# A change to a kernel

A Trainium2 kernel in raw Bass. Each change is traced through the code before it is run; then its result is given, and at the end why.

## The inputs

From the reference program:

~~~python
D_MODEL = 1024
BATCH = 1
SEQ = 1024
DEPTH = 1
DEC_BATCH = 8
DEC_SEQ = 4
PAST_LEN = 256
PAGE_SIZE = 128
SSM_WIDTH = D_MODEL // 2
SSM_GROUP_CH = 16
N_SSM_GROUPS = SSM_WIDTH // SSM_GROUP_CH
SSM_STATE = 64
HEAD_DIM = 64
HEADS_PER_GROUP = D_MODEL // 256
WINDOWS = (128, 512, 2048)
DILATIONS = (1, 4, 16)
N_ATTN_GROUPS = len(WINDOWS)
ATTN_QKV_WIDTH = N_ATTN_GROUPS * HEADS_PER_GROUP * HEAD_DIM
ATTN_OUT_WIDTH = HEADS_PER_GROUP * HEAD_DIM
IN_PROJ_WIDTH = SSM_WIDTH + 3 * ATTN_QKV_WIDTH
N_EXPERT_GROUPS = 4
EXPERTS_PER_GROUP = 8
N_EXPERTS = N_EXPERT_GROUPS * EXPERTS_PER_GROUP
TOP_K_IN_GROUP = 2
EXPERT_FF = D_MODEL // 4
RMS_EPS = 1e-6
NEG_INF = -1e30
kernel_name = "hybrid_s5_dilated_attn_hmoe_step"
~~~

The reference program's inputs, by name, type and shape:

~~~text
x_prompt: float32 [1, 1024, 1024]
x_sample: float32 [8, 4, 1024]
cache_k_w128: float32 [1, 8, 128, 4, 64]
cache_v_w128: float32 [1, 8, 128, 4, 64]
cache_k_w512: float32 [1, 8, 256, 4, 64]
cache_v_w512: float32 [1, 8, 256, 4, 64]
cache_k_w2048: float32 [1, 8, 256, 4, 64]
cache_v_w2048: float32 [1, 8, 256, 4, 64]
state_ssm_re: float32 [1, 8, 32, 64]
state_ssm_im: float32 [1, 8, 32, 64]
c_prompt: float32 [1, 1024]
c_sample: float32 [8, 1024]
w_ada: float32 [1, 1024, 6144]
b_ada: float32 [1, 6144]
g_norm_mix: float32 [1, 1024]
g_norm_ffn: float32 [1, 1024]
g_final: float32 [1024]
w_in: float32 [1, 1024, 2816]
ssm_a_re: float32 [1, 32, 64]
ssm_a_im: float32 [1, 32, 64]
ssm_b_re: float32 [1, 32, 64, 16]
ssm_b_im: float32 [1, 32, 64, 16]
ssm_c_re: float32 [1, 32, 16, 64]
ssm_c_im: float32 [1, 32, 16, 64]
ssm_log_step: float32 [1, 32]
ssm_d: float32 [1, 512]
w_glu: float32 [1, 512, 512]
w_br_ssm: float32 [1, 512, 1024]
w_br_attn: float32 [1, 256, 1024]
w_mgate: float32 [1, 1024, 2048]
b_mgate: float32 [1, 2048]
w_out: float32 [1, 1024, 1024]
w_router_grp: float32 [1, 1024, 4]
b_router_grp: float32 [1, 4]
w_router_exp: float32 [1, 1024, 32]
b_router_exp: float32 [1, 32]
w_exp_gate: float32 [1, 32, 1024, 256]
w_exp_up: float32 [1, 32, 1024, 256]
w_exp_down: float32 [1, 32, 256, 1024]
~~~

## The kernel

This version passes the check below. Parts that the changes do not touch are left out, as marked.

~~~python
import math
from contextlib import ExitStack
import numpy as np
import concourse.bass as bass
from concourse import mybir
ALU = mybir.AluOpType
ACT = mybir.ActivationFunctionType
AX = mybir.AxisListType
F32 = mybir.dt.float32
I32 = mybir.dt.int32
U32 = mybir.dt.uint32
P = 128
D = 1024
KT = D // P
SEQ = 1024
DEC_B, DEC_T = 8, 4
NS = DEC_B * DEC_T
N = SEQ + NS
TT = SEQ // P
NT = TT + 1
CH = 3
CW = N // CH
HEADS, HD = 4, 64
GROUPS = 3
DIL = (1, 4, 16)
WIN = (128, 512, 2048)
PAST = 256
SSM_W, SSM_G, SSM_C, SSM_S = 512, 32, 16, 64
SP2 = SSM_G // 2
L = 8
# ... lines 31 to 43 left out
NEG = -1e30
RING = 4
WB = 256
def rows_of(t):
    return P if t < TT else NS
class Counted:
    def __init__(self, sem):
        self.sem, self.n = sem, 0
    def step(self, eng, ins):
        self.n += 1
        ins.then_inc(self.sem, 1)
        eng.wait_ge(self.sem, self.n)
def build(nc, I, O, scratch):
    ctx = ExitStack()
    with ctx:
        def sb(name, shape, dt=F32, stack=ctx):
            return stack.enter_context(nc.sbuf_tensor(name, shape, dt))
        front_sems = []
        def sem(name):
            if front_sems is not None:
                s = nc.alloc_semaphore(name)
                front_sems.append(s)
                return s
            return ctx.enter_context(nc.semaphore(name))
        ident = sb("ident", [P, P])
        band_mask = sb("band_mask", [P, 2 * P])
        pair_mask = sb("pair_mask", [P, P])
        dec_mask = [sb(f"dec_mask{g}", [P, (128, 256, 64)[g] + NS]) for g in range(GROUPS)]
# ... lines 72 to 74 left out
        q_new = sb("q_new", [P, 6, NS])
        k_new = sb("k_new", [P, 6, NS])
        v_new = sb("v_new", [NS, 3 * WB])
        h_t = sb("h_t", [P, KT * N])
        ring = sb("ring", [P, RING, KT * WB])
        u_rows = sb("u_rows", [P, SSM_G, L, SSM_C])
        big = sb("big", [P, 19584])
        q_t = big[:, 0:6336].rearrange("p (c n) -> p c n", c=6)
        k_t = big[:, 6336:12672].rearrange("p (c n) -> p c n", c=6)
        v_rows = big[:, 12672:18816].rearrange("p (g t c) -> p g t c", g=GROUPS, t=TT)
        ht3 = h_t[:, :].rearrange("p (k n) -> p k n", k=KT)
        psum = ctx.enter_context(nc.psum_tensor("psum", [P, 8, 512], F32))
        bank = [psum[:, i, :] for i in range(8)]
# ... lines 88 to 96 left out
        in_blk = [("q", b) for b in range(3)] + [("k", b) for b in range(3)] + [("v", b) for b in range(3)]
        order = ada_blk[:8]
# ... lines 99 to 104 left out
        U_AT = [max(n for n in range(len(order)) if n % RING == 2 + w) for w in range(2)]
        SQ = WB // 4
        def samples_product(out, w, k):
            for x in range(4):
                m = nc.tensor.matmul(out[NS * x:NS * x + NS, 0:SQ], ht3[:, k, SEQ:N], w[:, k, SQ * x:SQ * (x + 1)],
                                     start=(k == 0), stop=(k == KT - 1))
            return m
        def block_src(kind, b):
            w, c = (w_ada, b * WB) if kind == "ada" else (w_in, IN_COL[kind] + b * WB)
            return w[:, c:c + WB].rearrange("(k p) c -> p k c", p=P)
        units = [("x", t, hf) for t in range(NT) for hf in range(2)]
        first_unit, last_unit = {}, {}
# ... lines 117 to 131 stand in the diff
        s_unit, s_ev = sem("unit_in_psum"), {"dve": sem("unit_copied_dve"), "act": sem("unit_copied_act")}
        s_ada, s_ac, s_adt, s_modv = (sem("ada_block_in_psum"), sem("ada_block_copied"), sem("ada_rows_turned"),
                                      sem("modulation_ready"))
        s_ct, s_cv = sem("cond_transposed"), sem("cond_copied")
        s_sig, s_silu, s_ssq, s_ms, s_sqrt, s_xn = (sem("cond_sigmoid"), sem("cond_silu"), sem("square_sums"),
                                                     sem("mean_square"), sem("root_ready"), sem("x_normed"))
        s_hmd, s_hma = sem("channels_modulated_dve"), sem("channels_modulated_act")
# ... lines 139 to 141 left out
        s_ksl = sem("k_rows_stored")
        s_vin, s_vready, s_vout = sem("vector_bias_loaded"), sem("vectors_ready"), sem("vectors_stored")
        with ExitStack() as st:
            part = sb("ada_parts", [1 + DEC_B, 4, WB], stack=st)
            wide = sb("ada_wide", [P, WB], stack=st)
# ... lines 147 to 151 left out
            ssq = sb("ssq", [P, NT], stack=st)
            rstd = sb("rstd", [P, NT], stack=st)
            iq = sb("iq", [P, 256], I32, stack=st)
            ip = sb("ip", [P, 4], I32, stack=st)
            fq = sb("fq", [P, 4, 256], stack=st)
# ... lines 157 to 168 stand in the diff
                return bank[6 if paired(b) and b % 2 else 7][:, 0:WB]
            with nc.Block() as block:
                @block.sync
                def _(sp):
                    sp.dma_start(c_rows[0:1, :], I["c_prompt"]).then_inc(s_small, 16)
# ... lines 174 to 179 left out
                        sp.dma_start(xr[:, 4 * i:4 * i + 4, :],
                                     I["x_prompt"][0, 4 * i * P:4 * (i + 1) * P].rearrange("(t p) d -> p t d", p=P)).then_inc(s_xrow[i], 16)
                    sp.dma_start(xr[0:NS, TT, :], I["x_sample"].rearrange("b t d -> (b t) d")).then_inc(s_xrow[1], 16)
                    for n, blk in enumerate(order):
                        if n >= RING:
# ... lines 185 to 190 stand in the diff
                            sp.dma_start(ring[:, n % RING, :], w_ada[n * P:(n + 1) * P, 0:2 * D]).then_inc(s_w[n % RING], 16)
                            continue
                        sp.dma_start(ring[:, n % RING, :].rearrange("p (k c) -> p k c", k=KT),
                                     block_src(*blk)).then_inc(s_w[n % RING], 16)
                    for w in range(2):
                        kind, b = order[U_AT[w]]
                        assert kind == "ada" and U_AT[w] % RING == 2 + w
                        sp.wait_ge(s_ada, b + 1)
                        sp.dma_start(ring[:, 2 + w, :].rearrange("p (k c) -> p k c", k=KT), block_src("u", w)).then_inc(s_w[2 + w], 16)
                @block.gpsimd
                def _(pool):
# ... lines 202 to 205 left out
                    nc.gpsimd.iota(iq[:, :], pattern=[[1, 256]], base=0, channel_multiplier=0).then_inc(s_iota, 1)
                    nc.gpsimd.iota(ip[:, 0:1], pattern=[[0, 1]], base=0, channel_multiplier=1).then_inc(s_iota, 1)
                    pool.wait_ge(s_adt, 1)
                    pool.wait_ge(s_ssq, 2)
                    pool.dma_start(vec, I["b_ada"][0:1, 2 * D:6 * D].to_broadcast([1 + DEC_B, 4 * D])).then_inc(s_vin, 16)
                    pool.dma_start(g_vec, I["g_norm_ffn"][0:1, :].to_broadcast([1 + DEC_B, D])).then_inc(s_vin, 16)
                    def store_vector(v):
                        pool.wait_ge(s_vready, v + 1)
                        cols = slice(v * D, (v + 1) * D)
                        pool.dma_start(scratch["vector_p"][:, cols], vec[0:1, cols]).then_inc(s_vout, 16)
# ... lines 216 to 236 stand in the diff
                    pe.wait_ge(s_id, 1)
                    pe.wait_ge(s_small, 96)
                    pe.wait_ge(s_silu, 1)
                    for k in range(KT):
                        nc.tensor.transpose(bank[0][:, 16 * k:16 * k + 9], c_rows[:, k * P:(k + 1) * P],
                                            ident[0:9, 0:9])
                    nc.tensor.transpose(bank[0][:, 256:336], p_rows[:, :], ident[0:80, 0:80]).then_inc(s_ct, 1)
                    pe.wait_ge(s_cv, 2)
                    def ada(n, b):
                        pe.wait_ge(s_w[n % RING], 16 * (n // RING + 1))
                        w = ring[:, n % RING, :].rearrange("p (k c) -> p k c", k=KT)
                        pe.wait_ge(s_ac, b - 1 if paired(b) and b > 8 else b)
                        for k in range(KT):
                            m = nc.tensor.matmul(ada_bank(b)[32 * (k % 4):32 * (k % 4) + 32, :], c_t[:, k, :], w[:, k, :],
                                                 start=(k < 4), stop=(k >= 4))
                        m.then_inc(s_ada, 1)
                    def ada_channels(k):
                        pe.wait_ge(s_w[k % RING], 16 * (k // RING + 1))
                        for x in range(4):
                            m = nc.tensor.matmul(bank[7][32 * x:32 * x + 32, :], c_t[:, k, :], ring[:, k % RING, 512 * x:512 * (x + 1)],
                                                 start=(k == 0), stop=(k == KT - 1))
                        m.then_inc(s_ada, 1)
                    def turn_ada():
                        pe.wait_ge(s_ac, KT)
                        for i in range(4):
# ... lines 262 to 268 stand in the diff
                            pe.wait_ge(s_xn, t + 1)
                            for hf in range(2):
                                e = 2 * t + hf
                                bank_free(e)
                                r = rows_of(t)
                                for k in range(4):
                                    m = nc.tensor.transpose(bank[e % NB][:, k * P:k * P + r],
                                                            xr[0:r, t, (4 * hf + k) * P:(4 * hf + k + 1) * P],
                                                            ident[0:r, 0:r])
                                m.then_inc(s_unit, 1)
# ... lines 279 to 289 left out
                    def channel_ready(k):
                        if k % 2 == 0:
                            pe.wait_ge(s_hmd, 2 + k // 2)
                        else:
                            pe.wait_ge(s_hma, 1 + k // 2)
                    def turn_k(m0):
# ... lines 296 to 303 stand in the diff
                        for c in range(2):
# ... lines 305 to 332 stand in the diff
                                bank_free(e)
                                for k in range(KT):
                                    if t == TT:
                                        m = samples_product(bank[e % NB], w, k)
                                        continue
                                    m = nc.tensor.matmul(bank[e % NB][:, 0:WB], token_cols(b, t, ht3[:, k, :]), w[:, k, :],
                                                         start=(k == 0), stop=(k == KT - 1))
                                m.then_inc(s_unit, 1)
                                e += 1
                def copy_unit(e, u, eng, nceng):
                    kind, a, b = u
                    src = bank[e % NB]
                    s = s_ev[owner[e]]
                    dve = owner[e] == "dve"
                    def copy(dst, view):
# ... lines 348 to 357 stand in the diff
                    else:
                        copy(v_rows[:, a, b, :], src[:, 0:WB]).then_inc(s, 1)
                @block.scalar
                def _(act):
# ... lines 362 to 365 left out
                    for part, tiles in enumerate((range(4), range(4, NT))):
# ... lines 367 to 373 left out
                        cols = slice(tiles[0], tiles[-1] + 1)
                        nc.scalar.activation(rstd[:, cols], ssq[:, cols], ACT.Sqrt).then_inc(s_sqrt, 1)
                    for e, u in enumerate(units):
                        if u[0] != "x" and units[e - 1][0] == "x":
                            act.wait_ge(s_modv, 2)
                            act.wait_ge(s_ev["dve"], evac_count(2 * NT - 2))
                            act.wait_ge(s_ev["act"], evac_count(2 * NT - 1))
# ... lines 381 to 386 stand in the diff
                        if u[0] == "x":
                            _, t, hf = u
                            r = rows_of(t)
                            nc.scalar.activation(ht3[:, 4 * hf:4 * hf + 4, t * P:t * P + r],
                                                 bank[e % NB].rearrange("p (k n) -> p k n", k=4)[:, :, 0:r], ACT.Copy).then_inc(s_ev["act"], 1)
# ... lines 392 to 394 left out
                def _(dve):
# ... lines 396 to 405 left out
                    def copy_ada(b):
                        dve.wait_ge(s_ada, b + 1)
                        V.tensor_copy(wide[:, :], ada_bank(b)).then_inc(s_ac, 1)
                        dve.wait_ge(s_ac, b + 1)
                        for x in range(4):
                            m = V.tensor_copy(part[:, x, :], wide[32 * x:32 * x + 1 + DEC_B, :])
                        c.step(dve, m)
                        if b == 8:
                            dve.wait_ge(s_vin, 32)
                        cols = slice((b - 8) * WB, (b - 7) * WB)
                        c.step(dve, V.tensor_tensor(part[:, 0:2, :], part[:, 0:2, :], part[:, 2:4, :], ALU.add))
                        c.step(dve, V.tensor_tensor(part[:, 0, :], part[:, 0, :], part[:, 1, :], ALU.add))
                        c.step(dve, V.tensor_tensor(vec[:, cols], vec[:, cols], part[:, 0, :], ALU.add))
                        if 16 <= b < 20:
                            c.step(dve, V.scalar_tensor_tensor(out=vec[:, cols], in0=vec[:, cols], scalar=1.0,
                                                               in1=g_vec[:, (b - 16) * WB:(b - 15) * WB], op0=ALU.add, op1=ALU.mult))
                        if b % 4 == 3:
                            dve.sem_inc(s_vready, 1)
# ... lines 424 to 432 left out
                    def copy_turned(units_):
                        for e in units_:
                            if owner[e] != "dve":
                                continue
                            _, t, hf = units[e]
                            r = rows_of(t)
# ... lines 439 to 448 stand in the diff
                    dve.wait_ge(s_adt, 1)
                    turned_ada = bank[6].rearrange("p (c x q) -> p x c q", c=4, x=4)
                    for x in range(2):
                        m = V.tensor_tensor(mod_t[:, 4 * x:4 * x + 4, :], turned_ada[:, x, :, 0:9],
                                            prm_t[:, 4 * x:4 * x + 4].unsqueeze(2).to_broadcast([P, 4, 9]), ALU.add)
                    m.then_inc(s_modv, 1)
# ... lines 455 to 461 left out
                    dve.sem_inc(s_modv, 1)
                    dve.wait_ge(s_ev["act"], evac_count(2 * NT - 1))
                    dve.wait_ge(s_ev["dve"], evac_count(2 * NT - 2))
                    h_s = ht3[:, :, SEQ:N].rearrange("p k (b t) -> p k b t", t=DEC_T)
                    per_seq = [P, KT, DEC_B, DEC_T]
                    c.step(dve, V.tensor_tensor(h_s, h_s, gain1[:, :, 1:9].unsqueeze(3).to_broadcast(per_seq), ALU.mult))
                    V.tensor_tensor(h_s, h_s, mod_t[:, 0:8, 1:9].unsqueeze(3).to_broadcast(per_seq), ALU.add).then_inc(s_hmd, 1)
# ... lines 469 to 523 stand in the diff
                            copy_k(job_at[e])
                        if u[0] == "x" or owner[e] != "dve":
# ... lines 526 to 538 stand in the diff
        kb_before = [sum(nkb[:u]) for u in range(len(att) + 1)]
        NU = len(att)
        def place(rows, g, t):
            if g == 0:
                return rows[t * P:(t + 1) * P]
            if g == 1:
                return rows[512 * (t // 4) + t % 4:512 * (t // 4 + 1):4]
            return rows[t:SEQ:8]
        c_rows4 = big[:, 18816:19328].rearrange("p (a c) -> p a c", a=4)
        h_rows4 = big[:, 19328:19584].rearrange("p (a c) -> p a c", a=2)
# ... lines 549 to 558 left out
        ATT_UNITS = NU - U_UNITS
        s_uu, s_uc = sem("u_unit_in_psum"), sem("u_unit_copied")
        def wait_pt_copied(eng, x):
            eng.wait_ge(s_pta if x % 2 == 0 else s_ptd, x // 2 + 1)
        with ExitStack() as st:
# ... lines 564 to 570 left out
            with nc.Block() as block:
                @block.gpsimd
                def _(pool):
# ... lines 574 to 580 left out
                    for g in range(GROUPS):
                        for t in range(TT):
                            dst = O[f"pv{g}"][0, 0].rearrange("s h d -> s (h d)")
# ... lines 584 to 586 left out
                            elif g == 1:
                                if t < 4:
                                    continue
                                dst = dst.rearrange("(i r) c -> r i c", r=4)[t % 4]
                            else:
                                dst = dst.rearrange("(i r) c -> r i c", r=8)[t]
                            pool.dma_start(dst, v_rows[:, g, t, :]).then_inc(s_vst, 16)
                            total += 1
                        dst = O[f"sv{g}"][0].rearrange("b t h d -> (b t) (h d)")
                        pool.dma_start(dst, v_new[:, g * WB:(g + 1) * WB]).then_inc(s_vst, 16)
# ... lines 597 to 600 left out
                def _(pe):
                    def scores(u):
# ... lines 603 to 605 left out
                        for h in range(HEADS):
                            par, k2 = h % 2, h // 2
                            lo = HD * par
# ... lines 609 to 629 left out
                    def u_unit(i):
                        b, t = i // NT, i % NT
                        pe.wait_ge(s_w[2 + b], 16 * (U_AT[b] // RING + 2))
# ... lines 633 to 679 left out
                def _(dve):
                    V = nc.vector
                    for i in range(NU + 1):
# ... lines 683 to 698 left out
                        if i < U_UNITS:
# ... lines 700 to 705 left out
                            else:
                                V.tensor_copy(u_rows[:, 16 * b:16 * b + 16, t, :],
                                              bank[7][:, 0:WB].rearrange("p (g c) -> p g c", c=SSM_C)).then_inc(s_uc, 1)
# ... lines 709 to 717 left out
                def _(act):
                    A = nc.scalar
                    for i in range(NU + 2):
# ... lines 721 to 731 left out
                        if 1 <= i <= NU:
                            for x in range(kb_before[i - 1], kb_before[i]):
                                if x % 2 == 0:
# ... lines 735 to 737 left out
                                    A.activation(pt_sb[:, (i - 1) % 2, x - kb_before[i - 1], :, :],
                                                 bank[4].rearrange("p (s c) -> p s c", s=HEADS), ACT.Copy).then_inc(s_pta, 1)
                        if i >= 2:
                            u = i - 2
                            act.wait_ge(s_pv, u + 1)
                            A.activation(o_sb[:, u % OB, :, 0:HD], bank[6][:, 0:WB].rearrange("p (h d) -> p h d", h=HEADS),
                                         ACT.Copy).then_inc(s_o, 1)
                        if U_UNITS <= i < NU:
# ... lines 746 to 752 left out
                            act.dma_start(scratch["gates"][u // 3, :, u % 3 * CW:(u % 3 + 1) * CW], g_att[:, u % GB, :]).then_inc(s_gst[u % GB], 16)
                            if u == ATT_UNITS - 1:
                                act.dma_start(ring[:, 0, :].rearrange("p (k c) -> p k c", k=KT),
                                              I["w_mgate"][0][:, 2 * WB:3 * WB].rearrange("(k p) c -> p k c", p=P)).then_inc(s_gw[0], 16)
                @block.sync
                def _(sp):
# ... lines 759 to 763 left out
                    for u, (g, t) in enumerate(att):
# ... lines 765 to 770 left out
                        dst = place(scratch["att_rows"].rearrange("n g h d -> n g (h d)")[:, g, :], g, t)
# ... lines 772 to 838 left out
        with ExitStack() as st:
# ... lines 840 to 847 left out
            s2 = sb("s2", [P, 288], stack=st)
# ... lines 849 to 866 left out
            with nc.Block() as block:
                @block.sync
                def _(sp):
                    def load_cache(src, dst, s, g):
                        rows = src[0].rearrange("n s h d -> n s (h d)")
# ... lines 872 to 930 left out
                def _(pe):
                    T_ = nc.tensor
                    done = [ATT_UNITS]
# ... lines 934 to 959 left out
                    for g in range(GROUPS):
# ... lines 961 to 975 left out
                        for nn in range(DEC_B):
                            for h in range(HEADS):
                                hp, lo = h // 2, 64 * (h % 2)
                                T_.matmul(bank[2][h * NS:(h + 1) * NS, 0:DK[g]], q_z[lo:lo + 64, hp, nn * NS:(nn + 1) * NS],
                                          kv[lo:lo + 64, nn, hp, :], start=(nn == 0), stop=(nn == DEC_B - 1))
                        for h in range(HEADS):
                            hp, lo = h // 2, 64 * (h % 2)
# ... lines 983 to 1017 left out
                def _(dve):
# ... lines 1019 to 1168 left out
                    lo, tm = tot[0], tot[1]
# ... lines 1170 to 1195 left out
                def _(act):
                    A = nc.scalar
                    done = [ATT_UNITS]
# ... lines 1199 to 1264 left out
        with ExitStack() as st:
# ... lines 1266 to 1278 left out
            with nc.Block() as block:
                @block.sync
                def _(sp):
# ... lines 1282 to 1287 left out
                    for t in range(DEC_T):
                        src = scratch["u_new"].rearrange("(b t) (g c) -> t b g c", t=DEC_T, c=SSM_C)[t]
# ... lines 1290 to 1323 left out
                def _(act):
# ... lines 1325 to 1354 left out
                    for n in range(SP2):
# ... lines 1356 to 1358 left out
                        src = bank[6 + n % 2]
                        src = src[:, 0:272].rearrange("p (i c) -> p i c", i=2)
# ... lines 1361 to 1383 left out
                def _(pe):
# ... lines 1385 to 1410 left out
                    for i in range(8):
                        r, lo = i % 2, 64 * (i % 2)
# ... lines 1413 to 1460 left out
                    for q in range(4):
# ... lines 1462 to 1468 left out
                        for j in range(4):
                            n = 4 * q + j
                            for r in range(2):
                                lo = 64 * r
# ... lines 1473 to 1673 left out
        cap, first, over = (limits[:, i, :] for i in range(3))
# ... lines 1675 to 1700 left out
        def take(*shape):
            n = int(np.prod(shape))
            v = R[:, at[0]:at[0] + n]
            at[0] += n
            if len(shape) == 2:
                v = v.rearrange("p (a b) -> p a b", a=shape[0])
            if len(shape) == 3:
                v = v.rearrange("p (a b c) -> p a b c", a=shape[0], b=shape[1])
            return v
# ... lines 1710 to 1716 left out
        both, earlier = take(NT, NE), take(NT, NE)
# ... lines 1718 to 2529 left out
def kernel(**inputs):
# ... lines 2531 to 2541 left out
    for name, shape in _SCRATCH:
        scratch[name] = nc.dram_tensor("tmp_" + name, shape, F32).ap()
# ... lines 2544 to 2546 left out
~~~

## The check

Each version is built for the chip and then run in the instruction-level simulator with its race detector on. The run must end, and the outputs must be finite and agree with the reference within bounds. A version can fail by a data race, a semaphore race, a deadlock, NaN or inf, wrong values, a read of memory that it has not written, or a refusal by the build. The simulator fills memory that was never written with NaN and refuses most reads of bytes that still belong to an earlier tile. The race detector takes semaphore waits and drains, with what follows from them, as order. Queue order serves between TensorE's matmuls and transposes, except in the row-tile case below; on another engine it does not order a compute instruction's write after an earlier compute instruction's read, whatever the distance. It also counts as data races, when nothing orders them, two engines on one PSUM bank and 32-partition quadrant, reads included; two matmuls from different row tiles of one tiling mode into one bank and quadrant; and two Pool instructions in which different Q7 cores both read or both write the same 16 partitions, the cores being counted from each operand's start partition. A wait on an engine's compute instruction covers its earlier compute instructions. Most reads of SBUF or PSUM bytes last written under another tensor's name are refused, padding included.

## Change 1, to the kernel above

~~~diff
--- before.py
+++ after.py
@@ -117,15 +117,27 @@
         for blk in order:
             first_unit[blk] = len(units)
             kind, b = blk
-            if kind in "qk":
-                units += [(kind, 2 * b + c, n) for c in range(2) for n in range(CH)]
-            elif kind == "v":
+            if kind == "v":
                 units += [(kind, b, t) for t in range(NT)]
             last_unit[blk] = len(units)
         NB = 6
         owner = ["dve" if (e % 2 == 0 or e < 8) else "act" for e in range(len(units))]
         def evac_count(e):
             return sum(1 for i in range(e + 1) if owner[i] == owner[e])
+        QK = in_blk[:6]
+        products = []
+        for g in range(len(QK)):
+            products += [(g, "P1"), (g, "rows")] + ([(g - 1, "P4"), (g - 1, "P3")] if g else []) + [(g, p) for p in ("P5", "P6", "P2", "P7")]
+        products += [(len(QK) - 1, "P4"), (len(QK) - 1, "P3")]
+        nth = {p: i + 1 for i, p in enumerate(products)}
+        HALF = SEQ // 2
+        u_mem = u_rows[:, :, :, :].rearrange("p g j c -> p (g j c)")
+        t_sum = [big[:, 12672 + 2048 * i:14720 + 2048 * i].rearrange("p (k n) -> p k n", k=4) for i in range(3)]
+        t_sum.append(u_mem[:, 0:2048].rearrange("p (k n) -> p k n", k=4))
+        w_sum = u_mem[:, 2048:4096].rearrange("p (i k c) -> p i k c", i=4, k=4)
+        q_srow = big[0:NS, 18816:19584]
+        s_pr, s_pa, s_pd = sem("product_in_psum"), sem("product_taken_act"), sem("product_taken_dve")
+        s_sp0, s_sd = sem("sums_ready_pool"), sem("sums_ready_dve")
         s_id, s_small, s_xrow = sem("identity_ready"), sem("small_loaded"), [sem(f"x_rows_loaded{i}") for i in range(2)]
         s_iota = sem("iota_ready")
         s_w = [sem(f"weights{i}_loaded") for i in range(RING)]
@@ -157,12 +169,32 @@
             fp = sb("fp", [P, 4], stack=st)
             tmpm = sb("tmpm", [P, 256], stack=st)
             krow = sb("krow", [P, 2, WB], stack=st)
+            k_srow = sb("k_sample_rows", [NS, 3 * WB], stack=st)
             xr = big[:, 19584 - NT * D:19584].rearrange("p (t d) -> p t d", t=NT)
             vec = ada_rows[0:1 + DEC_B, :]
             g_vec = sq[0:1 + DEC_B, :]
-            k_jobs = [(g, t) for g in range(GROUPS) for t in range(NT)
-                      if t == TT or t >= TT - min(WIN[g], SEQ) // P]
-            job_at = {last_unit[("k", 2)] + 3 + 3 * n // 2: n for n in range(len(k_jobs))}
+            k_jobs = [(g, t) for g in range(GROUPS) for t in range(TT - min(WIN[g], SEQ) // P, TT)]
+            FIRST_V = 2 * NT
+            job_at = {FIRST_V + 3 + 3 * n // 2: n for n in range(len(k_jobs))}
+            def w_block(g):
+                n = order.index(QK[g])
+                return ring[:, n % RING, :].rearrange("p (k c) -> p k c", k=KT)
+            def block_loaded(eng, g):
+                n = order.index(QK[g])
+                eng.wait_ge(s_w[n % RING], 16 * (n // RING + 1))
+            def sums_of(g):
+                w = w_block(g)
+                a11, a12, a21, a22 = (w[:, 4 * j:4 * j + 4, P * i:P * (i + 1)] for i in range(2) for j in range(2))
+                s1, s2, s3, s4 = (w_sum[:, i] for i in range(4))
+                return [(s1, a21, a22, ALU.add), (s2, s1, a11, ALU.subtract), (s3, a11, a21, ALU.subtract), (s4, a12, s2, ALU.subtract)]
+            def quarter(g, i, j):
+                dst = q_t if QK[g][0] == "q" else k_t
+                return dst[:, 2 * QK[g][1] + i, HALF * j:HALF * (j + 1)]
+            def sample_rows(g):
+                rows = q_srow if QK[g][0] == "q" else k_srow
+                return rows[:, WB * QK[g][1]:WB * (QK[g][1] + 1)]
+            def bank_of(g, x):
+                return bank[3 * (g % 2) + x]
             def paired(b):
                 return b < 20
             def ada_bank(b):
@@ -185,6 +217,8 @@
                             old = order[n - RING]
                             if old[0] == "ada":
                                 sp.wait_ge(s_ada, old[1] + 1)
+                            elif old in QK:
+                                sp.wait_ge(s_pr, nth[QK.index(old), "P3"])
                             else:
                                 sp.wait_ge(s_unit, last_unit[old])
                         if n < KT:
@@ -216,21 +250,29 @@
                         for t in range(DEC_T):
                             pool.dma_start(scratch["vector_s"][:, cols].rearrange("(b t) c -> t b c", t=DEC_T)[t],
                                            vec[1:1 + DEC_B, cols]).then_inc(s_vout, 16)
+                    block_loaded(pool, 0)
+                    done = 0
+                    for out, a, b_, op in sums_of(0):
+                        done += 1
+                        nc.gpsimd.tensor_tensor(out, a, b_, op).then_inc(s_sp0, 1)
+                        pool.wait_ge(s_sp0, done)
+                    pool.wait_ge(s_hmd, 1 + KT // 2)
+                    pool.wait_ge(s_hma, KT // 2)
+                    nc.gpsimd.tensor_tensor(t_sum[2], ht3[:, 4:8, HALF:SEQ], ht3[:, 0:4, HALF:SEQ], ALU.subtract).then_inc(s_sp0, 1)
                     for v in range(3):
                         store_vector(v)
+                    pool.wait_ge(s_pa, 3 * len(QK) - 1)
+                    for g in range(GROUPS):
+                        pool.dma_start(O[f"sk{g}"][0].rearrange("b t h d -> (b t) (h d)"), k_srow[:, g * WB:(g + 1) * WB]).then_inc(s_ksl, 16)
                     out_k = {0: "k0", 1: "k1", 2: "k2"}
                     for n, (g, t) in enumerate(k_jobs):
                         if n == 12:
                             store_vector(3)
                         pool.wait_ge(s_kt_ev, n + 1)
-                        if t < TT:
-                            lo = t - (TT - min(WIN[g], SEQ) // P)
-                            dst = O["p" + out_k[g]][0, 0].rearrange("s h d -> s (h d)")[lo * P:(lo + 1) * P, :]
-                            pool.dma_start(dst, krow[:, n % 2, :]).then_inc(s_ksl, 16)
-                        else:
-                            dst = O["s" + out_k[g]][0].rearrange("b t h d -> (b t) (h d)")
-                            pool.dma_start(dst, krow[0:NS, n % 2, :]).then_inc(s_ksl, 16)
-                        pool.wait_ge(s_ksl, 16 * (n + 1))
+                        lo = t - (TT - min(WIN[g], SEQ) // P)
+                        dst = O["p" + out_k[g]][0, 0].rearrange("s h d -> s (h d)")[lo * P:(lo + 1) * P, :]
+                        pool.dma_start(dst, krow[:, n % 2, :]).then_inc(s_ksl, 16)
+                        pool.wait_ge(s_ksl, 16 * (GROUPS + n + 1))
                     pool.wait_ge(s_vout, 16 * 4 * (1 + DEC_T))
                 @block.tensor
                 def _(pe):
@@ -262,7 +304,13 @@
                             m = nc.tensor.transpose(bank[6][:, i * P:(i + 1) * P], ada_rows[:, i * P:(i + 1) * P], ident[:, :])
                         m.then_inc(s_adt, 1)
                     def bank_free(e):
-                        if e >= NB:
+                        if FIRST_V <= e < FIRST_V + NB:
+                            g = len(QK) - 2 + (e - FIRST_V) // 3
+                            if e == FIRST_V:
+                                pe.wait_ge(s_modv, 4)
+                            pe.wait_ge(s_pa, 3 * g + 3)
+                            pe.wait_ge(s_pd, 5 * g + 5)
+                        elif e >= NB:
                             pe.wait_ge(s_ev[owner[e - NB]], evac_count(e - NB))
                     def turn_x(tiles):
                         for t in tiles:
@@ -296,8 +344,8 @@
                         g, t = k_jobs[m0]
                         if m0 == 0:
                             pe.wait_ge(s_ac, 20)
-                            for e0 in range(last_unit[("k", 2)] - 2, last_unit[("k", 2)]):
-                                pe.wait_ge(s_ev[owner[e0]], evac_count(e0))
+                            pe.wait_ge(s_pa, 3 * len(QK))
+                            pe.wait_ge(s_pd, 5 * len(QK))
                         else:
                             pe.wait_ge(s_kt_ev, m0)
                         r = rows_of(t)
@@ -305,28 +353,86 @@
                             m = nc.tensor.transpose(bank[6][0:r, c * P:(c + 1) * P],
                                                     k_t[:, 2 * g + c, t * P:t * P + r], ident[:, :])
                         m.then_inc(s_kt, 1)
-                    for n in range(8, len(order)):
+                    def product(g, name):
+                        w = w_block(g)
+                        a11, a12, a22 = w[:, 0:4, 0:P], w[:, 4:8, 0:P], w[:, 4:8, P:2 * P]
+                        lo, hi = slice(0, HALF), slice(HALF, SEQ)
+                        s1, s2, s3, s4 = (w_sum[:, i] for i in range(4))
+                        a, h, x, first, last = {
+                            "P1": (a11, ht3[:, 0:4, lo], 0, True, False),
+                            "P2": (a12, ht3[:, 4:8, lo], 0, False, True),
+                            "P3": (s4, ht3[:, 4:8, hi], 2, False, True),
+                            "P4": (a22, t_sum[3], 1, False, True),
+                            "P5": (s1, t_sum[0], 2, True, False),
+                            "P6": (s2, t_sum[1], 1, True, False),
+                            "P7": (s3, t_sum[2], 1, False, False)}[name]
+                        sums, done = (s_sd, 3 + 4 * (g - 1)) if g else (s_sp0, 0)
+                        if name == "P1":
+                            block_loaded(pe, g)
+                            if g >= 2:
+                                pe.wait_ge(s_pa, 3 * (g - 2) + 3)
+                        if name == "P2":
+                            pe.wait_ge(s_pa, 3 * g + 1)
+                        if name == "P3":
+                            pe.wait_ge(sums, done + 4)
+                            pe.wait_ge(s_pd, 5 * g + 3)
+                        if name == "P4":
+                            pe.wait_ge(s_sd, 3)
+                            pe.wait_ge(s_pd, 5 * g + 2)
+                        if name == "P5":
+                            pe.wait_ge(sums, done + 1)
+                            pe.wait_ge(s_sd, 1)
+                            if g >= 2:
+                                pe.wait_ge(s_pd, 5 * (g - 2) + 5)
+                        if name == "P6":
+                            pe.wait_ge(sums, done + 2)
+                            pe.wait_ge(s_sd, 2)
+                            if g >= 2:
+                                pe.wait_ge(s_pd, 5 * (g - 2) + 4)
+                        if name == "P7":
+                            pe.wait_ge(sums, done + 3)
+                            pe.wait_ge(s_sp0, 5)
+                            pe.wait_ge(s_pd, 5 * g + 1)
+                        for k in range(4):
+                            if g == 0 and name in ("P1", "P2"):
+                                channel_ready(k if name == "P1" else k + 4)
+                            m = nc.tensor.matmul(bank_of(g, x), a[:, k, :], h[:, k, :], start=(first and k == 0), stop=(last and k == 3),
+                                                 skip_group_check=True)
+                        m.then_inc(s_pr, 1)
+                    def sample_rows_of(g):
+                        if g == 0:
+                            for k in range(KT):
+                                channel_ready(k)
+                        else:
+                            pe.wait_ge(s_pa, 3 * (g - 1) + 2)
+                            pe.wait_ge(s_ac, 8 + 2 * g)
+                        for k in range(KT):
+                            m = samples_product(bank[7][:, WB:2 * WB], w_block(g), k)
+                        m.then_inc(s_pr, 1)
+                    def turn_sample_rows():
+                        pe.wait_ge(s_pa, 3 * len(QK) - 1)
+                        for c in range(12):
+                            rows = (q_srow if c < 6 else k_srow)[:, c % 6 * P:(c % 6 + 1) * P]
+                            m = nc.tensor.transpose(bank[0][:, NS * c:NS * (c + 1)], rows, ident[0:NS, 0:NS])
+                        m.then_inc(s_adt, 1)
+                    for g, name in products:
+                        if (g, name) == (len(QK) - 1, "P4"):
+                            turn_sample_rows()
+                        if name == "rows":
+                            sample_rows_of(g)
+                            continue
+                        product(g, name)
+                        if name == "P7":
+                            for n in range(order.index(QK[g]) + 1, order.index(QK[g]) + 3):
+                                ada(n, order[n][1])
+                    for n in range(order.index(("v", 0)), len(order)):
                         kind, b = order[n]
                         if kind == "ada":
                             ada(n, b)
                             continue
                         pe.wait_ge(s_w[n % RING], 16 * (n // RING + 1))
                         w = ring[:, n % RING, :].rearrange("p (k c) -> p k c", k=KT)
-                        if kind in "qk":
-                            for c in range(2):
-                                for j in range(CH):
-                                    bank_free(e + j)
-                                for k in range(KT):
-                                    if e == 2 * NT:
-                                        channel_ready(k)
-                                    for j in range(CH):
-                                        m = nc.tensor.matmul(bank[(e + j) % NB][:, 0:CW], w[:, k, c * P:(c + 1) * P],
-                                                             ht3[:, k, j * CW:(j + 1) * CW],
-                                                             start=(k == 0), stop=(k == KT - 1))
-                                        if k == KT - 1:
-                                            m.then_inc(s_unit, 1)
-                                e += CH
-                        else:
+                        if kind == "v":
                             for t in range(NT):
                                 if e in job_at:
                                     turn_k(job_at[e])
@@ -348,10 +454,7 @@
                         if dve:
                             return nc.vector.tensor_copy(dst, view)
                         return nc.scalar.activation(dst, view, ACT.Copy)
-                    if kind in "qk":
-                        dst = q_t if kind == "q" else k_t
-                        copy(dst[:, a, b * CW:(b + 1) * CW], src[:, 0:CW]).then_inc(s, 1)
-                    elif b == TT:
+                    if b == TT:
                         for x in range(4):
                             m = copy(v_new[:, a * WB + SQ * x:a * WB + SQ * (x + 1)], src[NS * x:NS * x + NS, 0:SQ])
                         m.then_inc(s, 1)
@@ -381,6 +484,19 @@
                             for k in range(1, KT, 2):
                                 nc.scalar.activation(ht3[:, k, 0:SEQ], ht3[:, k, 0:SEQ], ACT.Identity,
                                                      bias=mod_t[:, k, 0:1], scale=gain1[:, k, 0:1]).then_inc(s_hma, 1)
+                            for g in range(len(QK)):
+                                act.wait_ge(s_pr, nth[g, "P1"])
+                                nc.scalar.activation(quarter(g, 1, 0), bank_of(g, 0), ACT.Copy).then_inc(s_pa, 1)
+                                act.wait_ge(s_pr, nth[g, "rows"])
+                                for x in range(4):
+                                    m = nc.scalar.activation(sample_rows(g)[:, SQ * x:SQ * (x + 1)], bank[7][NS * x:NS * x + NS, WB:WB + SQ], ACT.Copy)
+                                m.then_inc(s_pa, 1)
+                                act.wait_ge(s_pr, nth[g, "P2"])
+                                nc.scalar.activation(quarter(g, 0, 0), bank_of(g, 0), ACT.Copy).then_inc(s_pa, 1)
+                            act.wait_ge(s_adt, 2)
+                            for i, dst in enumerate((q_new, k_new)):
+                                nc.scalar.activation(dst[:, :, :], bank[0][:, 6 * NS * i:6 * NS * (i + 1)].rearrange("p (c n) -> p c n", c=6),
+                                                     ACT.Copy).then_inc(s_modv, 1)
                         if owner[e] != "act":
                             continue
                         act.wait_ge(s_unit, e + 1)
@@ -439,10 +555,52 @@
                             dve.wait_ge(s_unit, e + 1)
                             V.tensor_copy(ht3[:, 4 * hf:4 * hf + 4, t * P:t * P + r],
                                           bank[e % NB].rearrange("p (k n) -> p k n", k=4)[:, :, 0:r]).then_inc(s_ev["dve"], 1)
+                    J, J4, JN, J2 = (fq[:, k, :] for k in range(4))
+                    def additive(dst, w):
+                        c.step(dve, V.tensor_scalar(dst, tmpm[:, 0:w], -1.0, -NEG, ALU.add, ALU.mult))
+                    def build_masks():
+                        dve.wait_ge(s_iota, 2)
+                        c.step(dve, V.tensor_copy(fq[:, 0, :], iq[:, :]))
+                        c.step(dve, V.tensor_copy(fp[:, 0:1], ip[:, 0:1]))
+                        c.step(dve, V.tensor_scalar(ip[:, 1:2], ip[:, 0:1], 3, None, ALU.bitwise_and))
+                        c.step(dve, V.tensor_copy(fp[:, 1:2], ip[:, 1:2]))
+                        c.step(dve, V.tensor_scalar(ip[:, 2:3], ip[:, 0:1], 31, 2, ALU.bitwise_and, ALU.logical_shift_right))
+                        c.step(dve, V.tensor_copy(fp[:, 2:3], ip[:, 2:3]))
+                        c.step(dve, V.tensor_scalar(ip[:, 3:4], ip[:, 0:1], 1, None, ALU.bitwise_and))
+                        c.step(dve, V.tensor_copy(fp[:, 3:4], ip[:, 3:4]))
+                        for k, (a, b, o0, o1) in enumerate(((3, None, ALU.bitwise_and, None),
+                                                            (31, 2, ALU.bitwise_and, ALU.logical_shift_right),
+                                                            (1, None, ALU.bitwise_and, None))):
+                            if o1 is None:
+                                c.step(dve, V.tensor_scalar(tmpm[:, :].bitcast(I32), iq[:, :], a, None, o0))
+                            else:
+                                c.step(dve, V.tensor_scalar(tmpm[:, :].bitcast(I32), iq[:, :], a, b, o0, o1))
+                            c.step(dve, V.tensor_copy(fq[:, 1 + k, :], tmpm[:, :].bitcast(I32)))
+                        c.step(dve, V.tensor_scalar(tmpm[:, 0:P], J[:, 0:P], fp[:, 0:1], None, ALU.is_ge))
+                        additive(band_mask[:, 0:P], P)
+                        c.step(dve, V.tensor_scalar(tmpm[:, 0:P], J[:, 0:P], fp[:, 0:1], None, ALU.is_le))
+                        additive(band_mask[:, P:2 * P], P)
+                        c.step(dve, V.scalar_tensor_tensor(out=tmpm[:, 0:P], in0=J2[:, 0:P], scalar=fp[:, 3:4],
+                                                           in1=tmpm[:, 0:P], op0=ALU.is_equal, op1=ALU.mult))
+                        additive(pair_mask[:, :], P)
+                    def build_sample_masks():
+                        c.step(dve, V.tensor_scalar(tmpm[:, 0:P], J[:, 0:P], fp[:, 1:2], None, ALU.is_ge))
+                        additive(dec_mask[0][:, 0:128], 128)
+                        c.step(dve, V.tensor_scalar(tmpm[:, :], J4, fp[:, 1:2], None, ALU.is_equal))
+                        additive(dec_mask[1][:, 0:256], 256)
+                        additive(dec_mask[2][:, 0:64], 64)
+                        for g in range(GROUPS):
+                            op, w = (ALU.is_le if g == 0 else ALU.is_equal), (128, 256, 64)[g]
+                            c.step(dve, V.tensor_scalar(tmpm[:, 0:NS], J4[:, 0:NS], fp[:, 1:2], None, op))
+                            c.step(dve, V.scalar_tensor_tensor(out=tmpm[:, 0:NS], in0=JN[:, 0:NS], scalar=fp[:, 2:3],
+                                                               in1=tmpm[:, 0:NS], op0=ALU.is_equal, op1=ALU.mult))
+                            additive(dec_mask[g][:, w:w + NS], NS)
+                    build_masks()
                     normalise(0, range(4))
                     copy_turned(range(8))
                     normalise(1, range(4, NT))
                     copy_turned(range(8, 2 * NT))
+                    build_sample_masks()
                     dve.wait_ge(s_ada, KT)
                     V.tensor_copy(ada_rows[:, 0:512], bank[7]).then_inc(s_ac, KT)
                     dve.wait_ge(s_cv, 2)
@@ -469,55 +627,52 @@
                     for k in range(0, KT, 2):
                         V.tensor_scalar(ht3[:, k, 0:SEQ], ht3[:, k, 0:SEQ], gain1[:, k, 0:1], mod_t[:, k, 0:1],
                                         ALU.mult, ALU.add).then_inc(s_hmd, 1)
-                    def build_masks():
-                        dve.wait_ge(s_iota, 2)
-                        c.step(dve, V.tensor_copy(fq[:, 0, :], iq[:, :]))
-                        c.step(dve, V.tensor_copy(fp[:, 0:1], ip[:, 0:1]))
-                        c.step(dve, V.tensor_scalar(ip[:, 1:2], ip[:, 0:1], 3, None, ALU.bitwise_and))
-                        c.step(dve, V.tensor_copy(fp[:, 1:2], ip[:, 1:2]))
-                        c.step(dve, V.tensor_scalar(ip[:, 2:3], ip[:, 0:1], 31, 2, ALU.bitwise_and, ALU.logical_shift_right))
-                        c.step(dve, V.tensor_copy(fp[:, 2:3], ip[:, 2:3]))
-                        c.step(dve, V.tensor_scalar(ip[:, 3:4], ip[:, 0:1], 1, None, ALU.bitwise_and))
-                        c.step(dve, V.tensor_copy(fp[:, 3:4], ip[:, 3:4]))
-                        for k, (a, b, o0, o1) in enumerate(((3, None, ALU.bitwise_and, None),
-                                                            (31, 2, ALU.bitwise_and, ALU.logical_shift_right),
-                                                            (1, None, ALU.bitwise_and, None))):
-                            if o1 is None:
-                                c.step(dve, V.tensor_scalar(tmpm[:, :].bitcast(I32), iq[:, :], a, None, o0))
-                            else:
-                                c.step(dve, V.tensor_scalar(tmpm[:, :].bitcast(I32), iq[:, :], a, b, o0, o1))
-                            c.step(dve, V.tensor_copy(fq[:, 1 + k, :], tmpm[:, :].bitcast(I32)))
-                        J, J4, JN, J2 = (fq[:, k, :] for k in range(4))
-                        def additive(dst, w):
-                            c.step(dve, V.tensor_scalar(dst, tmpm[:, 0:w], -1.0, -NEG, ALU.add, ALU.mult))
-                        c.step(dve, V.tensor_scalar(tmpm[:, 0:P], J[:, 0:P], fp[:, 0:1], None, ALU.is_ge))
-                        additive(band_mask[:, 0:P], P)
-                        c.step(dve, V.tensor_scalar(tmpm[:, 0:P], J[:, 0:P], fp[:, 0:1], None, ALU.is_le))
-                        additive(band_mask[:, P:2 * P], P)
-                        c.step(dve, V.scalar_tensor_tensor(out=tmpm[:, 0:P], in0=J2[:, 0:P], scalar=fp[:, 3:4],
-                                                           in1=tmpm[:, 0:P], op0=ALU.is_equal, op1=ALU.mult))
-                        additive(pair_mask[:, :], P)
-                        c.step(dve, V.tensor_scalar(tmpm[:, 0:P], J[:, 0:P], fp[:, 1:2], None, ALU.is_ge))
-                        additive(dec_mask[0][:, 0:128], 128)
-                        c.step(dve, V.tensor_scalar(tmpm[:, :], J4, fp[:, 1:2], None, ALU.is_equal))
-                        additive(dec_mask[1][:, 0:256], 256)
-                        additive(dec_mask[2][:, 0:64], 64)
-                        for g in range(GROUPS):
-                            op, w = (ALU.is_le if g == 0 else ALU.is_equal), (128, 256, 64)[g]
-                            c.step(dve, V.tensor_scalar(tmpm[:, 0:NS], J4[:, 0:NS], fp[:, 1:2], None, op))
-                            c.step(dve, V.scalar_tensor_tensor(out=tmpm[:, 0:NS], in0=JN[:, 0:NS], scalar=fp[:, 2:3],
-                                                               in1=tmpm[:, 0:NS], op0=ALU.is_equal, op1=ALU.mult))
-                            additive(dec_mask[g][:, w:w + NS], NS)
+                    def take(out, other, where):
+                        taken[0] += 1
+                        V.tensor_tensor(out, other, where, ALU.add).then_inc(s_pd, 1)
+                        dve.wait_ge(s_pd, taken[0])
+                    taken = [0]
+                    summed = [3]
+                    def weight_sums(g, which):
+                        for i in which:
+                            out, a, b_, op = sums_of(g)[i]
+                            summed[0] += 1
+                            V.tensor_tensor(out, a, b_, op).then_inc(s_sd, 1)
+                            dve.wait_ge(s_sd, summed[0])
+                    dve.wait_ge(s_hmd, 1 + KT // 2)
+                    dve.wait_ge(s_hma, KT // 2)
+                    lo, hi = slice(0, HALF), slice(HALF, SEQ)
+                    V.tensor_tensor(t_sum[0], ht3[:, 0:4, hi], ht3[:, 0:4, lo], ALU.subtract).then_inc(s_sd, 1)
+                    dve.wait_ge(s_sd, 1)
+                    V.tensor_tensor(t_sum[1], ht3[:, 4:8, hi], t_sum[0], ALU.subtract).then_inc(s_sd, 1)
+                    dve.wait_ge(s_sd, 2)
+                    V.tensor_tensor(t_sum[3], ht3[:, 4:8, lo], t_sum[1], ALU.subtract).then_inc(s_sd, 1)
+                    for g in range(len(QK)):
+                        dve.wait_ge(s_pa, 3 * g + 1)
+                        dve.wait_ge(s_pr, nth[g, "P6"])
+                        take(quarter(g, 0, 1), quarter(g, 1, 0), bank_of(g, 1))
+                        dve.wait_ge(s_pr, nth[g, "P7"])
+                        take(quarter(g, 1, 1), quarter(g, 1, 0), bank_of(g, 1))
+                        take(quarter(g, 1, 1), quarter(g, 1, 1), bank_of(g, 2))
+                        if g + 1 < len(QK):
+                            block_loaded(dve, g + 1)
+                            weight_sums(g + 1, range(3))
+                        copy_ada(8 + 2 * g)
+                        copy_ada(9 + 2 * g)
+                        dve.wait_ge(s_pr, nth[g, "P4"])
+                        take(quarter(g, 1, 0), quarter(g, 1, 0), bank_of(g, 1))
+                        dve.wait_ge(s_pr, nth[g, "P3"])
+                        take(quarter(g, 0, 1), quarter(g, 0, 1), bank_of(g, 2))
+                        if g + 1 < len(QK):
+                            weight_sums(g + 1, range(3, 4))
                     def copy_k(n):
                         dve.wait_ge(s_kt, n + 1)
                         if n >= 2:
-                            dve.wait_ge(s_ksl, 16 * (n - 1))
+                            dve.wait_ge(s_ksl, 16 * (GROUPS + n - 1))
                         r = rows_of(k_jobs[n][1])
                         V.tensor_copy(krow[0:r, n % 2, :], bank[6][0:r, 0:WB]).then_inc(s_kt_ev, 1)
                     for e, u in enumerate(units):
-                        if u[0] != "x" and units[e - 1][0] == "x":
-                            build_masks()
-                        for b in range(8, 24):
+                        for b in range(20, 24):
                             if first_unit[("ada", b)] == e:
                                 copy_ada(b)
                         if e in job_at:
@@ -526,13 +681,11 @@
                             continue
                         dve.wait_ge(s_unit, e + 1)
                         copy_unit(e, u, dve, V)
-                    for b in range(8, 24):
+                    for b in range(20, 24):
                         if first_unit[("ada", b)] == len(units):
                             copy_ada(b)
                     for e0 in (len(units) - 1, len(units) - 2):
                         dve.wait_ge(s_ev[owner[e0]], evac_count(e0))
-                    V.tensor_copy(q_new[:, :, :], q_t[:, :, SEQ:N]).then_inc(s_modv, 1)
-                    V.tensor_copy(k_new[:, :, :], k_t[:, :, SEQ:N]).then_inc(s_modv, 1)
         att = [(g, t) for g in range(GROUPS) for t in range(TT)]
         has_prev = [(g == 0 and t >= 1) or (g == 1 and t >= 4) for g, t in att]
         nkb = [2 if h else 1 for h in has_prev]
~~~

### Trace

1. The hunks in order.
 - Lines 117-131: q and k leave `units`. A `products` list, `nth`, `t_sum`, `w_sum` (in `u_rows`), `q_srow` (in `big`) and semaphores `s_pr`, `s_pa`, `s_pd`, `s_sp0`, `s_sd` arrive.
 - 157-168: adds `k_sample_rows` [32, 768], cuts `k_jobs` to prompt tiles, sets `FIRST_V`, and adds helpers; `bank_of` uses banks 0-5.
 - 185: the ring reload of a q/k slot waits on `s_pr`.
 - 216: Pool makes group 0's weight sums and `t_sum[2]`, and stores the sample k rows.
 - 262, 296: `bank_free` and `turn_k` get new waits.
 - 348, 381: ScalarE copies P1, the sample rows and P2.
 - 439, 469: masks move earlier; VectorE makes the sums and runs `take`.
 - 526: the old `q_new`/`k_new` copies go.

2. Arithmetic. Is the seven-product scheme right? S1=a21+a22, S2=S1-a11, S3=a11-a21, S4=a12-S2; T1=b12-b11, T2=b22-T1, T3=b22-b12, and `t_sum[3]` = b21-T2, the negated T4.
 - Bank 0 holds P1, then P1+P2 = C11.
 - Bank 1 holds P6, then P6+P7, then P6+P7-P4.
 - Bank 2 holds P5, then P5+P3.
 - `take` gives quarter(0,1)=P1+P6, quarter(1,1)=P1+P6+P7 then +P5 = C22, quarter(1,0)=P1+P6+P7-P4 = C21, and quarter(0,1)+P5+P3 = C12.
 All four results are right.

3. Banks 0-5. Does a write meet a reader? P2 waits `s_pa` 3g+1 (P1 copied). P7 waits `s_pd` 5g+1, P4 5g+2, P3 5g+3. For g=2, P1 waits `s_pa` 3, P5 waits `s_pd` 5 and P6 waits 4, so banks 0-2 of group 0 are drained. For g=0 and 1, `channel_ready` rests on `s_hmd`, which VectorE raises only after waiting for all x units on both copy semaphores. Banks 0-5 close.

4. Bank 0 and the v units. `turn_sample_rows` waits `s_pa` 17, beyond 15 (group 4's P2 copy). The v unit e=18 waits `s_modv` 4, `s_pa` 15 and `s_pd` 25; e=21 waits 18 and 30. `s_modv` reaches 2 from VectorE, and ScalarE has waited for 2 before adding 3 and 4. Closed.

5. Weight sums. Group 1's s1-s3 (`s_sd` 4-6) are written after VectorE waits for P7 of group 0, so P5, P6 and P7 have read the old ones. s4 (`s_sd` 7) follows the wait for P3. P3 of g=1 waits 3+4=7. For g=0 Pool's counts 1-4 are the sums and 5 is `t_sum[2]`. Closed.

6. Memory reuse. `t_sum[0..2]` lie at 12672-18816 of `big`, over `v_rows`. The first v copy waits `s_unit` from PE, after P7 of group 5. `xr` has been read before `s_hmd` rises. All are views of `big` or `u_rows`, so names match. `q_srow` ends at 19584 and holds 768 columns, as three 256-wide blocks need.

7. Ring and deadlock. `ada` follows P7 for the two entries after each q/k block, so q0, ada 8, ada 9, q1 sit at n=8-11. n=12 waits for P3 of group 0. That P3 needs P1 and rows of group 1 (n=11, which waits on ada 7) and `s_ac` 10, from copies of ada 8 and 9 made after VectorE has waited for block 1. No cycle appears. Pool waits on `s_hmd` and `s_hma` only after issuing the loads behind `s_vin`, so `copy_ada(8)` is not starved.

8. Store counts. `k_jobs` has 1+4+8=13 entries, and `job_at` runs from 21 to 39, below the 45 units. Three sample stores then job 0 make `s_ksl` 64 = 16*(3+0+1), a full total, and VectorE's wait for n=2 is 16*4=64. Closed.

9. Bank 7. `ada_bank(b)` gives even b bank 7, columns 0:256, on all four quadrants through `[32 * (k % 4):...]`. `sample_rows_of` writes bank 7 columns 256-319 on the same quadrants, and ScalarE reads them: `bank[7][NS * x:NS * x + NS, WB:WB + SQ]`. Is each pair ordered?
 - Rows of g after earlier ada: `s_ac` 8+2g covers copies of ada 6+2g and 7+2g. Ordered.
 - Rows of g after ScalarE's read of rows g-1: `s_pa` 3(g-1)+2. Ordered.
 - ada(8+2g) after ScalarE's read of rows g: this read raises `s_pa` to 3g+2.

10. The third pair is followed for g=0. PE issues P1, rows, P5, P6, P2, P7, ada(8). P5 waits `s_sp0` 1 and `s_sd` 1; P6 waits 2 and 2; P2 waits `s_pa` 1, the P1 copy only. P7 waits `s_sp0` 5 and `s_pd` 1, and VectorE's first `take` itself waited `s_pa` 1. Then `ada(8)` waits `s_w` and `s_ac` 8, both independent of the row copy. SP loads that slot after `s_ada`, not after ScalarE. So nothing PE has waited on covers `s_pa` 2. A wait covers earlier instructions of its engine, and the row copies come after the P1 copy, so value 1 does not reach them.

11. Does a middle group close it? For g=2 the PE waits are `s_pa` 3 (P1), 5 (rows), 7 (P2) and `s_pd` up to 11 (P7), then `ada(12)` waits `s_ac` 11. The row copy is `s_pa` 8, first waited for by `sample_rows_of(3)`, after ada(12). The gap recurs in every group. The last, g=5, is followed by ada(18); PE waits for value 17 only in `turn_sample_rows`, later.

12. Do separate columns help? The Trainium skill's PSUM page states that a collision counts by bank and 32-partition quadrant, whatever the addresses. Columns 0-255 against 256-319 do not separate the two. `copy_ada(8+2g)` adds a second unordered pair: VectorE reads bank 7 after `s_ada` and `s_pa` 3g+1 only, while ScalarE may still be reading the rows.

13. Remaining places. Masks moved before `normalise` still wait `s_iota` 2, and the later sample masks read `fq` and `fp` written by the same stepped chain. `turn_k` waits `s_pa` 18 and `s_pd` 30, covering every `k_t` write. Pool's new operands are all SBUF, so its lack of PSUM access is respected. Growth in SBUF is 3 KiB per partition, and the total cannot be formed from what is printed.

14. Weighing. Values, counts, ring order and banks 0-6 hold. Bank 7 does not: ScalarE's read of the sample rows has no order against ada(8+2g)'s matmuls or VectorE's copy of them. In practice at least four long products lie between, so a physical overlap is unlikely, but order is taken from waits and drains, and none here gives it on any schedule. The forecast is a PSUM bank race, first met at group 0 with ada(8).

Verdict before the run: it fails with a data race (chance of passing: 8 in 100).

### Result

The version failed with a data race.

~~~text
PsumBankConflict: PSUM bank conflict (core 0): PE WRITE(psum) and the earlier Activation READ(psum) both use PSUM bank 7, partitions 0-31, and nothing orders them: the earlier instruction is Activation instruction #23 and engine PE is only synchronized with Activation instructions through #22.
Prior Instruction I-1439 : ACT Activation wait:S[product_in_psum]>=2 out=[dt.float32@big_set+18816:[[19584, 32], [1, 64]]] in=[dt.float32@psum_set+3840:[[4096, 32], [1, 64]], 0, 1, 0] func=ActivationFunctionType.Copy 
Current Instruction I-452 :  PE Matmult wait:S[ada_block_copied]>=8 out=[dt.float32@psum_set+3584:[[4096, 32], [1, 256]]] in=[dt.float32@ring_set+2048:[[8192, 128], [1, 256]], dt.float32@c_t_set:[[256, 128], [1, 32]]] start_tensor_calc=True stop_tensor_calc=False tile_size=(128, 32) tile_position=(0, 0) 
~~~

## Trying a fix

Steps 9 and 10 found this fault. The Activation read waits `product_in_psum` 2 and reads psum+3840, the rows of g=0; `ada(8)` is the PE write at 3584, with only `s_ac` 8. PE must wait for `s_pa` 3g+2 before each pair's `ada`.

~~~diff
--- before.py
+++ after.py
@@ -424,4 +424,5 @@
                         product(g, name)
                         if name == "P7":
+                            pe.wait_ge(s_pa, 3 * g + 2)
                             for n in range(order.index(QK[g]) + 1, order.index(QK[g]) + 3):
                                 ada(n, order[n][1])
~~~

ScalarE raises `s_pa` to 3g+2 with its last row copy, so all four reads precede `ada(8+2g)`. VectorE's `copy_ada` waits `s_ada` behind that, which also closes the pair of step 12. The copy needs only products already issued, P1 and rows, so no cycle arises, and no memory or count changes. What remains is a fault the early stop hid, perhaps in the accumulating banks, the moved masks or left-out users of the semaphores. Chance of passing: 85 in 100.

The patched version passed the check.

The pass confirms the cure: PE now waits for ScalarE's row copies before each even `ada`, and VectorE's copy follows through `s_ada`. It gives up the overlap of that read with `ada`, which the bank rule forbids in a quadrant they share. The cause's "with only `s_ac` 8" is too narrow: `ada` also has `pe.wait_ge(s_w[n % RING], 16 * (n // RING + 1))`, which orders no row copy. The patched version was not run on a chip.

## Why change 1 failed

The check, like the Trainium skill's PSUM page, counts by bank and 32-partition quadrant, so disjoint columns do not help. Before change 1 no q or k sample rows shared bank 7 with the `ada` blocks; q and k used banks 0-5 under `bank_free`.

On a chip the collision would be real if the accesses overlapped, but four products stand between and P7 waits behind the P1 copy, so overlap is unlikely; not run.

The trace in hindsight. The forecast was right. Step 10 decided it: it listed PE's waits and found "nothing PE has waited on covers `s_pa` 2". Step 12 supplied the bank and quadrant rule.

Recounts agree: for g=2 the waits are `s_pa` 3, 5, 7 and `s_pd` 11 against a row copy at 8; `k_jobs` holds 1+4+8=13; `s_ksl` stands at 64 after job 0.

Step 12's second pair, ScalarE against VectorE's `copy_ada`, is ordered in the patched version, where `ada` follows the wait. That version's pass settles, for the simulator, the doubts closed in steps 2 to 8. Step 7's block order rests partly on left-out lines that build `order`.

To carry over. When a change puts a new product into unused columns of a PSUM bank that another stream shares, check that every access by another engine to that bank and quadrant, reads included, is ordered with the new write and its reader. The order may come through a chain of waits or an explicit drain; in a chain, one wait must be for that access's semaphore value or a later one raised by a compute instruction of the same engine; an earlier value does not reach it.
